# A change to a kernel

A Trainium2 kernel in raw Bass. Each change is traced through the code before it is run; then its result is given, and at the end why.

## The inputs

From the reference program:

~~~python
D_MODEL = 1024
BATCH = 1
SEQ = 1024
DEPTH = 1
D_MIX = D_MODEL
RET_HEADS = 8
RET_HEAD_DIM = 64
RET_WIDTH = RET_HEADS * RET_HEAD_DIM
RET_CHUNK = 128
ROPE_BASE = 10000.0
DSA_HEADS = 8
DSA_HEAD_DIM = 64
DSA_WIDTH = DSA_HEADS * DSA_HEAD_DIM
DSA_LATENT = 128
IDX_HEADS = 8
IDX_DIM = 64
IDX_TOPK_MAX = 256
Q_BLOCK = 128
PLE_DIM = 256
D_FF = -(-8 * D_MODEL // (3 * 256)) * 256
EPS = 1e-6
IN_COLS = 4 * RET_WIDTH + DSA_WIDTH + DSA_LATENT + IDX_HEADS * IDX_DIM + IDX_DIM + IDX_HEADS
kernel_name = "hymba_style_retention_dsa_hybrid"
_drawn_inputs = setup_inputs
def setup_inputs(seed: int = 0) -> dict:
    key = jax.random.key(seed)
    ks = jax.random.split(key, 24)
    f32 = jnp.float32
    def nrm(k, shape, fan_in):
        return jax.random.normal(k, shape, f32) * (fan_in ** -0.5)
    def gain(k, shape):
        return 1.0 + 0.02 * jax.random.normal(k, shape, f32)
    def bias(k, shape):
        return 0.02 * jax.random.normal(k, shape, f32)
    L = DEPTH
    x = jax.random.normal(ks[0], (BATCH, SEQ, D_MODEL), f32)
    p = jax.random.normal(ks[1], (DEPTH, BATCH, SEQ, PLE_DIM), f32)
    offsets = jax.random.randint(ks[2], (BATCH, 1), 0, 1024, dtype=jnp.int32)
    positions = offsets + jnp.arange(SEQ, dtype=jnp.int32)[None, :]
    return {
        "x": x,
        "p": p,
        "positions": positions,
        "pre_mix_g": gain(ks[3], (L, D_MODEL)),
        "w_in": nrm(ks[4], (L, D_MODEL, IN_COLS), D_MODEL),
        "ret_norm_g": gain(ks[5], (L, RET_HEADS, RET_HEAD_DIM)),
        "ret_norm_b": bias(ks[6], (L, RET_HEADS, RET_HEAD_DIM)),
        "kv_norm_g": gain(ks[7], (L, DSA_LATENT)),
        "idx_k_norm_g": gain(ks[8], (L, IDX_DIM)),
        "idx_k_norm_b": bias(ks[9], (L, IDX_DIM)),
        "w_uk": nrm(ks[10], (L, DSA_HEADS, DSA_HEAD_DIM, DSA_LATENT), DSA_HEAD_DIM),
        "w_uv": nrm(ks[11], (L, DSA_HEADS, DSA_LATENT, DSA_HEAD_DIM), DSA_LATENT),
        "w_out": nrm(ks[12], (L, D_MIX, D_MODEL), D_MIX),
        "post_mix_g": gain(ks[13], (L, D_MODEL)),
        "pre_ffn_g": gain(ks[14], (L, D_MODEL)),
        "w_ffn_gate": nrm(ks[15], (L, D_MODEL, D_FF), D_MODEL),
        "w_ffn_up": nrm(ks[16], (L, D_MODEL, D_FF), D_MODEL),
        "w_ffn_down": nrm(ks[17], (L, D_FF, D_MODEL), D_FF),
        "post_ffn_g": gain(ks[18], (L, D_MODEL)),
        "w_ple_up": nrm(ks[19], (L, PLE_DIM, D_MODEL), PLE_DIM),
        "w_ple_gate": nrm(ks[20], (L, D_MODEL, D_MODEL), D_MODEL),
        "ple_norm_g": gain(ks[21], (L, D_MODEL)),
    }
def setup_inputs(seed=0):
    import zlib
    import numpy as np
    out = dict(_drawn_inputs(seed))
    spreads = {}
    factors = {'ret_norm_g': 20.082,
     'ret_norm_b': 19.814,
     'kv_norm_g': 5.943,
     'idx_k_norm_g': 3.347,
     'idx_k_norm_b': 3.91,
     'post_mix_g': 3.679,
     'pre_ffn_g': 3.819,
     'post_ffn_g': 19.524,
     'ple_norm_g': 23.85}
    for name, (base, spread) in spreads.items():
        noise = np.random.default_rng([zlib.crc32(name.encode()), seed]).standard_normal(out[name].shape)
        drawn = base * np.exp(spread * noise) if base else spread * noise
        out[name] = __import__('jax').numpy.asarray(drawn.astype(out[name].dtype))
    for name, factor in factors.items():
        out[name] = (out[name] * factor).astype(out[name].dtype)
    return out
~~~

## The kernel

This version passes the check below. Parts that the changes do not touch are left out, as marked.

~~~python
from contextlib import ExitStack
import numpy as np
import concourse.bass as bass
from concourse import mybir
F32 = mybir.dt.float32
F32R = mybir.dt.float32r
I32 = mybir.dt.int32
ALU = mybir.AluOpType
ACT = mybir.ActivationFunctionType
AX = mybir.AxisListType
P = 128
S = 1024
D = 1024
RT = S // P
KT = D // P
H = 8
HD = 64
NP = H // 2
# ... lines 19 to 42 left out
    return np.tile(inv_freq, (P, 1)), np.eye(P, dtype=np.float32), scales
# ... lines 44 to 48 left out
def build(nc, x, p, positions, pre_mix_g, w_in, ret_norm_g, ret_norm_b, kv_norm_g, idx_k_norm_g,
# ... lines 50 to 55 left out
    def sb(name, shape, at, dt=F32):
# ... lines 57 to 75 left out
    at = 0
# ... lines 77 to 91 left out
    AQ = sb("aq", [P, NP, S], 148)
# ... lines 93 to 133 left out
    QST = [sb(f"qst{i}", [P, H, P], a, F32R) for i, a in enumerate((72, 60))]
# ... lines 135 to 210 left out
    names = """a_sq v_var p_rs v_xn t_xt a_xh v_xl v_ang a_trig a_whi v_qlo a_kh v_kl p_wlo t_unit a_ev
        v_link p_link v_nrm p_nrs t_nt a_nt t_ix a_rl v_acc p_caus v_mask p_tri p_rot
        t_rb a_rb t_sc a_st p_st t_ro a_o a_silu p_zero v_lnv p_lnr v_y t_yr a_yrt
# ... lines 214 to 217 left out
        load_retg load_pn t_kb a_qhi p_gm st_x1 t_m0 a_m0 mix_sum load_mx p_yl v_yl v_wol a_yrh""".split()
# ... lines 219 to 257 left out
    HALF = (slice(0, HD), slice(HD, P))
# ... lines 259 to 339 left out
    WT_AT = dict(zip(list(range(3, 2 * FH - 2, 2)) + [2 * FH - 2, 2 * FH - 1], WT_ORDER))
# ... lines 341 to 365 left out
    def _(sp):
# ... lines 367 to 445 left out
        sp.wait_ge(s["p_zero"], 6)
# ... lines 447 to 562 left out
    def _(pe):
# ... lines 564 to 600 left out
        def unit(g):
            c, u = divmod(g, KT)
            if g >= 2:
                pe.wait_ge(s["a_ev"], g - 1)
                if g >= KT + 2:
                    pe.wait_ge(s["v_qlo"], min(g - 1 - KT, KT))
# ... lines 607 to 641 left out
                pe.wait_ge(s["a_rb"], n - 1)
            if ret_pair_due(n - RAHEAD - 1) is not None:
                pe.wait_ge(s["a_yrt"], ret_pair_due(n - RAHEAD - 1) + 1)
            rp, o = RP[hp % 2], bank(n % 2)
            pe.transpose(o[:, 0:P], rp[:, r, 0:P], ID)
            m = pe.transpose(o[:, P:2 * P], rp[:, r, P:2 * P], ID)
            if r < RT - 1:
                if 1 <= n <= RAHEAD:
                    keep_clock(6, 4)
                if n >= 1:
                    pe.wait_ge(s["a_rb"], n)
                v01 = rp[:, r, RV:RV + 384].rearrange("p (h c) -> p h c", h=2)[:, :, 0:HD]
                m = pe.matmul(bank(7, P), rp[:, r, P:2 * P], v01, start=(r == 0), stop=True, skip_group_check=(r > 0))
            m.then_inc(s["t_rb"], 1)
        def scores(n):
            hp, r = divmod(n, RT)
            pe.wait_ge(s["a_rb"], n + 1)
            if n >= 2:
                pe.wait_ge(s["a_st"], n - 1)
            for h in range(2):
                j = slice(HD * h, HD * h + HD)
                qk = QKT[hp % 2]
                m = pe.matmul(bank(2 + 2 * (n % 2) + h, P), qk[j, r, P:2 * P], qk[j, r, 0:P],
                              start=True, stop=True)
            m.then_inc(s["t_sc"], 1)
        def ret_out(n):
            hp, r = divmod(n, RT)
            pe.wait_ge(s["p_st"], n + 1)
            if n == 0:
                pe.wait_ge(s["p_zero"], 4)
            if n >= 1:
                pe.wait_ge(s["a_o"], n)
            o = bank(6, P)
            pe.matmul(o, QKT[hp % 2][:, r, 0:P], RST[hp % 2][:, r, :], start=True, stop=False)
            for h in range(2):
                m = pe.matmul(o, ST[n % 3][:, h * P:(h + 1) * P], RP[hp % 2][:, r, RV + h * P:RV + (h + 1) * P],
                              start=False, stop=(h == 1))
            m.then_inc(s["t_ro"], 1)
        def ret_transpose(hp):
            pe.wait_ge(s["v_y"], hp + 1)
            pe.wait_ge(s["a_rb"], min((hp + 2) * RT + YR_LAG + RAHEAD + 1, NP * RT))
            for r in range(RT):
                m = pe.transpose(pair(0)[:, r * P:(r + 1) * P], Y[:, r, :], ID)
            m.then_inc(s["t_yr"], 1)
        for n in range(RAHEAD):
            pair_bank(n)
        for n in range(NP * RT + RO_LAG):
            if n + RAHEAD < NP * RT:
                pair_bank(n + RAHEAD)
            if n < NP * RT:
                scores(n)
            if n >= RO_LAG:
                ret_out(n - RO_LAG)
            if ret_pair_due(n) is not None:
                ret_transpose(ret_pair_due(n))
        def tp_free(use):
            if tp_at[use] >= 1:
                pe.wait_ge(s["a_tp"], tp_at[use])
        def ms_free(use):
            a, v = ms_read(ms_at[use])
            if a:
                pe.wait_ge(s["a_ms"], a)
            if v:
                pe.wait_ge(s["v_ms"], v)
        def head_keys(h):
            if h == 0:
                pe.wait_ge(s["load_wuk"], 16 * 2)
                pe.wait_ge(s["a_nt"], 1)
            if h < 4:
                pe.wait_ge(s["a_m0"], RT // 2 + h + 1)
            else:
                pe.wait_ge(s["v_kl"], 1 + 1 + (0, 2, 1, 4)[h - 4])
            for k0 in range(0, S, 512):
                m = pe.matmul(pair(KEYS_PAIR[h])[:, k0:k0 + 512], WUK[:, h, :, :].rearrange("p j d -> p (j d)"),
                              CKVT[:, k0:k0 + 512], start=True, stop=True)
            m.then_inc(s["t_kb"], 1)
# ... lines 718 to 724 stand in the diff
                keep_clock(7, 12 if t == 2 else 3)
            if t >= 2:
                pe.wait_ge(s["v_lm"], t - 1)
            keys = (b + 1) * P
            qz = query_zeros(b)
            for k0 in range(0, keys, 512):
                k1 = min(k0 + 512, keys)
                o = pair(t % 2)[:, k0:k1]
                pe.matmul(o, QST[b % 2][:, h, :], KEYS_HI[h][:, k0:k1], start=True, stop=False)
                m = pe.matmul(o, qz[:, h, :], KEYS_LO[h // 2][:, k0:k1], start=False, stop=True)
            m.then_inc(s["t_lg"], 1)
        def prob_transposes(t):
            b = t // H
            tp_free(("tr", t))
            pe.wait_ge(s["a_ex"], t + 1)
            for j in range(b + 1):
                m = pe.transpose(pair(2)[:, j * P:(j + 1) * P], LM[t % 3][:, j * P:(j + 1) * P], ID)
            m.then_inc(s["t_tp"], 1)
        def prob_values(t):
            b, h = divmod(t, H)
            pe.wait_ge(s["a_tp"], tp_at[("tr", t)] + 1)
            if t % 4 == 0 and t >= 4:
                pe.wait_ge(s["a_ots"], t // 4)
            for j in range(b + 1):
                m = pe.matmul(bank(6)[:, (h % 4) * P:(h % 4 + 1) * P], CKV[:, j, :], PT[t % 2][:, j * P:(j + 1) * P],
                              start=(j == 0), stop=(j == b))
            m.then_inc(s["t_pv"], 1)
        def head_values(g):
            pe.wait_ge(s["a_ots"], g + 1)
            if g == 0:
                pe.wait_ge(s["load_wuk"], 16 * (2 + H))
            ms_free(("y", g))
            for hh in range(4):
                m = pe.matmul(bank(7)[:, hh // 2 * P:(hh // 2 + 1) * P], OTS[g % 2][:, hh * P:(hh + 1) * P],
                              WUV[:, 4 * (g % 2) + hh, :], start=(hh % 2 == 0), stop=(hh % 2 == 1))
            m.then_inc(s["t_ms"], 1)
        def y_transposes(b):
            ms_free(("yt", b))
            for k in range(NP):
                m = pe.transpose(bank(7)[:, k * P:(k + 1) * P], YD[:, k * P:(k + 1) * P], ID)
            m.then_inc(s["t_ms"], 1)
        def pair_outputs_transposes(hp):
            pe.wait_ge(s["v_y"], hp + 1)
            if hp == NP - 2:
                pe.wait_ge(s["a_st"], NP * RT)
            else:
                pe.wait_ge(s["a_nt"], 1)
            for r in range(RT):
                m = pe.transpose(pair(YR_PAIR[hp])[:, r * P:(r + 1) * P], Y[:, r, :], ID)
                if r == RT - 1 or r == 3 and hp == NP - 1:
                    m.then_inc(s["t_yr"], 1)
        def retention_mix(b, ks):
            if 0 in ks:
                if b == 0:
                    pe.wait_ge(s["v_wol"], NP)
                    pe.wait_ge(s["p_yl"], 2 * (NP - 2))
                elif b == 1:
                    pe.wait_ge(s["a_o"], NP * RT)
                elif b == 3:
                    pe.wait_ge(s["v_yl"], 2)
                elif b >= 4:
                    pe.wait_ge(s["a_m0"], b - 3)
            if b == 0 and 2 in ks:
                pe.wait_ge(s["p_yl"], 2 * (NP - 1))
            if b == 0 and NP - 1 in ks:
                pe.wait_ge(s["v_yl"], 1)
            rs = slice(b * P, (b + 1) * P)
            for k in ks:
                for dh in range(2):
                    ds = slice(dh * 512, (dh + 1) * 512)
                    m = mm3(pair(MIX_PAIR[b])[:, ds], YRH[k][:, rs], YRL[k][:, rs], WOH[:, k, ds], WOL[:, k, ds],
                            k == 0, k == ks[-1], 0 not in ks)
            if NP - 1 in ks:
                m.then_inc(s["t_m0"], 1)
        def out_projection(b, dh):
            if dh == 0:
# ... lines 801 to 1025 left out
    def _(act):
# ... lines 1027 to 1051 left out
        def evacuate(g):
# ... lines 1053 to 1056 left out
            if c == 1:
                for h, j in enumerate(HALF):
                    ins = sc.copy(QS[j, 2 * m + h, query_cols(g)], bank(g % 2, unit_width(g))[j, :])
            elif c == 6:
                ins = sc.copy(AQ[:, m, half * 512:(half + 1) * 512], o)
            elif c == 0:
                ins = sc.copy(AC[:, u, :], o[:, 0:SMALL])
            else:
                n, hp = g - 2 * KT, c - 2
                if n == 0:
                    act.wait_ge(s["p_zero"], 2)
# ... lines 1068 to 1111 left out
        def read_pair_bank(n):
            hp, r = divmod(n, RT)
            act.wait_ge(s["t_rb"], n + 1)
            if r == 0 and hp < 2:
                act.wait_ge(s["p_zero"], 3 + hp)
# ... lines 1117 to 1119 left out
            if r < RT - 1:
                for h, j in enumerate(HALF):
# ... lines 1122 to 1174 left out
        def query_hi(b):
# ... lines 1176 to 1180 left out
            q = QST[b % 2][:, :, :].rearrange("p (m h) c -> p m h c", h=2)
            if b >= 1:
                query_hi_alone(b)
            for h, j in enumerate(HALF):
                ins = sc.copy(q[j, :, h, :], AQ[j, :, b * P:(b + 1) * P])
            ins.then_inc(s["a_qhi"], 1)
        def query_hi_alone(b):
            act.wait_ge(s["p_zero"], 5 if b == 0 else 7 if b < RT - 1 else 8)
            q = query_zeros(b).rearrange("p (m h) c -> p m h c", h=2)
            for h, j in enumerate(HALF):
                sc.copy(q[j, :, h, :], AQ[j, :, b * P:(b + 1) * P])
# ... lines 1192 to 1279 left out
                    act.wait_ge(s["v_gl"], 1)
                elif g == G0 + 1:
                    act.wait_ge(st_h[0], hidden_stored(0))
                    act.wait_ge(s["v_hs"], 4)
                else:
                    act.wait_ge(s["t_gu"], gu_at(g - 2, 4))
                sc.copy(UH[slot][:, :, :], RAWS[slot][:, 1, 4:KT, :]).then_inc(s["a_gh"], 1)
        def silu_gate(f, half):
            n = PROLOGUE.index((f, half))
            act.wait_ge(s["t_gu"], n + 1)
            if n in (1, 3):
                act.wait_ge(s["v_ht"], n)
            sc.activation(SG[half][:, :], bank(4 * f + 2 * half), ACT.Silu).then_inc(s["a_sg"], 1)
        def first_term(g):
            act.wait_ge(s["t_gu"], gu_at(g, 1))
            if g > G0:
                act.wait_ge(s["v_ht"], ev_at[("c21", g - 1)])
            sc.copy(S1B[:, :], bank(g % 2)).then_inc(s["a_sg"], 1)
        def silu_first(g):
            act.wait_ge(s["t_gu"], gu_at(g, 2))
            act.wait_ge(s["v_ht"], ev_at[("h1", g - 1)] if g > G0 else 4)
            sc.activation(SG[0][:, :], bank(g % 2), ACT.Silu).then_inc(s["a_sg"], 1)
        def silu_second(g):
            act.wait_ge(s["v_ht"], ev_at[("c12", g)])
            sc.activation(U2B[:, :], U2B[:, :], ACT.Silu).then_inc(s["a_sg"], 1)
        def first_gate_hi(j):
            act.wait_ge(load_wr[0], 32)
            ins = sc.copy(WH[0][:, j, :, :], WR0[j][:, :, :])
            if j == 1:
                ins.then_inc(s["a_gh"], 1)
        def read_retention_mix(b):
            act.wait_ge(s["t_m0"], b + 1)
            if b >= 2:
                act.wait_ge(st_m0[b % 2], 16 * (b // 2))
            sc.copy(M0S[b % 2][:, :], pair(MIX_PAIR[b])).then_inc(s["a_m0"], 1)
        act.wait_ge(s["t_nt"], 2)
        act.wait_ge(s["v_y"], NP - 1)
        sc.copy(CKVT[:, :], pair(0)).then_inc(s["a_nt"], 1)
        read_ret(NP - 2)
        read_ret(NP - 1)
        query_hi(0)
        for b in range(RT):
            read_retention_mix(b)
        for h in range(H):
            if h == 3:
                query_hi_alone(0)
            head_keys_hi(h)
        for t in range(STEPS + TAIL):
            if at_block(t, 9) not in (None, RT - 1):
                mix_square(at_block(t, 9))
            if at_block(t, 8) == RT - 1:
                mix_square(RT - 1)
            if t == STEPS + 7:
                second_gate_hi()
            if at_late(t, SQ_LAG - 1 if t < STEPS else SQ_LAG) is not None:
                ffn_square(at_late(t, SQ_LAG - 1 if t < STEPS else SQ_LAG))
            if 1 <= t <= STEPS:
                exponent(t - 1)
            if at_block(t, 8) not in (None, RT - 1):
                read_mix(at_block(t, 8))
            if at_late(t - 1, FT_LAG) is not None and at_late(t - 1, FT_LAG) < RT - 1:
                read_ffn_rows(at_late(t - 1, FT_LAG))
            if at_block(t, 7) == RT - 1:
                read_mix(RT - 1)
            if 2 <= t <= STEPS + 1:
                read_probs(t - 2)
            if at_block(t, 6) is not None:
                read_y(at_block(t, 6))
            if at_half(t, 3) is not None:
                read_latent(at_half(t, 3))
            if t % H == 4 and t // H + 1 < RT:
                query_hi(t // H + 1)
            if at_late(t, FT_LAG) == RT - 1:
                read_ffn_rows(RT - 1)
                if t == STEPS + FT_LAG - 1:
                    silu_gate(0, 0)
# ... lines 1356 to 1362 stand in the diff
        for k in range(KT):
            if k == 0:
                act.wait_ge(s["st_x1"], 16 * RT)
                act.wait_ge(s["fn_made"], RT)
                act.wait_ge(s["a_tp"], len(tp_use))
            rows_hi(1, k)
        sum_rows_hi(1)
        sum_rows_hi(2)
        silu_gate(1, 0)
        sum_rows_hi(3)
        weights_hi(2, 0)
        silu_gate(0, 1)
        sum_rows_hi(4)
        weights_hi(2, 1)
        weights_hi(2, 2)
        silu_gate(1, 1)
        def down_hi(n):
            i = n % DRING
            act.wait_ge(load_dr[i], 32 * (n // DRING + 1))
            if n < 4:
                act.wait_ge(s["t_gu"], gu_at(FT - 2, 3))
                act.wait_ge(s["v_ws"], sums_at(FT - 1, 4))
            elif n < DRING:
                act.wait_ge(s["t_gu"], GU_ALL)
            else:
                act.wait_ge(s["t_dn"], dn_at(n - DRING))
            sc.copy(AH[i][:, :], RWA[i][:, :]).then_inc(s["a_dhh"], 1)
            sc.copy(BH[i][:, :], RWB[i][:, :]).then_inc(s["a_dhh"], 1)
        def store_hidden(g):
            phi, j = divmod(g, 2)
            act.wait_ge(s["v_ht"], ev_at[("hidden", g, 1) if g < 2 else ("h2", g)])
            src = HBP[j][:, :, :] if phi == 0 else HB[phi % 2][j]
            act.dma_start(h_dram[tile_of(g)], src).then_inc(st_h[phi % 2], 16)
        def store_row_sums(phi):
            act.wait_ge(s["v_hs"], 4 * (phi + 1))
            act.wait_ge(st_h[phi % 2], hidden_stored(phi))
            for j in range(2):
                act.dma_start(hs_dram[phi, j], HB[phi % 2][j]).then_inc(st_h[phi % 2], 16)
        def store_down_sums(phi):
            act.wait_ge(s["v_wt"], 4 * (WT_ORDER.index(phi) + 1))
            for i, b in enumerate((11, 12, 22, 21)):
                act.dma_start(wt_dram[phi, i], WT[b][:, :]).then_inc(s["move_wt"], 16)
        for g in range(2):
            store_hidden(g)
        for g in range(G0, FT):
            if g > G0:
                silu_second(g - 1)
            first_term(g)
            if g == G0:
                store_row_sums(0)
            else:
                store_hidden(g - 1)
            if g + 1 < FT:
                for part in range(3):
                    weights_hi(g + 1, part)
            else:
                for n in range(4):
                    down_hi(n)
            silu_first(g)
            if g in ROW_SUMS_AT:
                store_row_sums(ROW_SUMS_AT[g])
            if g in WT_AT:
                store_down_sums(WT_AT[g])
        silu_second(FT - 1)
        def square_into(use, src, col):
            if sq_at[use] >= 2:
                act.wait_ge(s["a_sqs"], sq_at[use] - 1)
            junk = JK2 if src.shape[1] == 512 else JF
            sc.activation(junk[:, :], src, ACT.Square, accum_out=SMF[:, col:col + 1]).then_inc(s["a_sqs"], 1)
        def square_half(dh, r):
            if dh == 0 and r < 4:
                act.wait_ge(s["a_fo"], 4 + r + 1)
            elif dh == 0:
                act.wait_ge(s["v_fo"], 12 + (r - 4) + 1)
            elif r < 4:
                act.wait_ge(s["v_fo"], 16 + r + 1)
# ... lines 1439 to 1504 left out
    def _(dve):
        v = nc.vector
        made = [0]
        def link(ins):
            made[0] += 1
            ins.then_inc(s["v_link"], 1)
            dve.wait_ge(s["v_link"], made[0])
# ... lines 1512 to 1517 left out
        def x_lo(r):
            dve.wait_ge(s["a_xh"], r + 1)
            rs = slice(r * P, (r + 1) * P)
            v.tensor_tensor(XTL[:, :, rs], pair(1 + r % 2).rearrange("p (k c) -> p k c", k=KT),
                            XTH[:, :, rs].bitcast(F32), ALU.subtract).then_inc(s["v_xl"], 1)
        def query_lo(g):
            dve.wait_ge(s["a_ev"], g + 1)
            for h, (j, i) in enumerate(zip(HALF, HALF[::-1])):
                q = QS[:, 2 * (g % 4) + h, query_cols(g)]
                ins = v.tensor_tensor(q[i, :], bank(g % 2, unit_width(g))[j, :], q[j, :].bitcast(F32), ALU.subtract)
            ins.then_inc(s["v_qlo"], 1)
        def rotation_angles():
# ... lines 1530 to 1535 left out
            link(v.tensor_scalar(ANK[:, :, :], ANK[:, :, :], MAGIC, None, ALU.subtract))
# ... lines 1537 to 1542 left out
            link(v.tensor_tensor(flat[1], flat[0], flat[1], ALU.subtract))
# ... lines 1544 to 1560 left out
        def key_norms(step):
            if step == 0:
# ... lines 1563 to 1567 left out
                link(v.tensor_tensor(NXM[:, :, :], ak, over(cols["mu"], HD), ALU.subtract))
# ... lines 1569 to 1589 left out
            elif step == 6:
                dve.wait_ge(s["a_kh"], 1)
                v.tensor_tensor(KL[:, :], pair(1), KH[:, :].bitcast(F32), ALU.subtract).then_inc(s["v_kl"], 1)
# ... lines 1593 to 1643 left out
        def ret_center(hp):
# ... lines 1645 to 1651 left out
            link(v.tensor_tensor(o16, o16, cols["ssn"].unsqueeze(2).to_broadcast([P, 2 * RT, HD]), ALU.subtract))
# ... lines 1653 to 1669 left out
        def last_ret_lo():
            for half in range(2):
                rs = slice(half * 512, (half + 1) * 512)
                dve.wait_ge(s["a_yrt"], NP + half)
                v.tensor_tensor(YRL[NP - 1][:, rs], pair(YR_PAIR[NP - 1])[:, rs], YRH[NP - 1][:, rs].bitcast(F32),
                                ALU.subtract).then_inc(s["v_yl"], 1)
        def out_weights_lo(k):
            dve.wait_ge(s["a_whi"], LAST + k + 1)
            v.tensor_tensor(WOL[:, k, :], WOR[:, k, :], WOH[:, k, :].bitcast(F32), ALU.subtract)\
# ... lines 1679 to 1699 left out
        def query_parts(b):
            dve.wait_ge(s["a_qhi"], b + 1)
            q = QST[b % 2][:, :, :].rearrange("p (m h) c -> p m h c", h=2)
            for h, (j, i) in enumerate(zip(HALF, HALF[::-1])):
                ins = v.tensor_tensor(q[i, :, h, :], AQ[j, :, b * P:(b + 1) * P], q[j, :, h, :].bitcast(F32), ALU.subtract)
            ins.then_inc(s["v_qlo"], 1)
        def head_keys_lo(h):
            dve.wait_ge(s["a_kh"], 1 + h + 1)
            j = HALF[h % 2]
            v.scalar_tensor_tensor(KEYS_LO[h // 2][j, :], pair(KEYS_PAIR[h])[j, :], HD ** -0.5,
                                   KEYS_HI[h][j, :].bitcast(F32), ALU.mult, ALU.subtract).then_inc(s["v_kl"], 1)
        last_ret_lo()
        query_parts(0)
# ... lines 1713 to 1749 left out
            v.tensor_tensor(MXS[:, :], MXA[:, :], MXS[:, :], ALU.add).then_inc(s["mix_sum"], 1)
# ... lines 1751 to 1759 left out
        def rows_lo(half, k):
# ... lines 1761 to 1764 left out
            v.tensor_tensor(FTL[:, k, rs], FTR[:, k, rs], FTH[half][:, k, :].bitcast(F32), ALU.subtract)\
             .then_inc(s["v_ftl"], 1)
        def second_gate_lo():
            dve.wait_ge(s["a_gh"], 2)
            v.tensor_tensor(WL[1][:, :, :, :], RAWS[1][:, :, :, :], WH[1][:, :, :, :].bitcast(F32),
                            ALU.subtract).then_inc(s["v_gl"], 1)
        def first_gate_lo():
            dve.wait_ge(s["a_gh"], 1)
            for j in range(2):
                ins = v.tensor_tensor(WL[0][:, j, :, :], WR0[j][:, :, :], WH[0][:, j, :, :].bitcast(F32), ALU.subtract)
# ... lines 1775 to 1784 left out
        def sum_row(i, part):
            if i == 1 and part < 2:
# ... lines 1787 to 1793 left out
                ins = v.tensor_tensor(TS[1][:, :, cs], second_rows(K0, cs), FTH[0][:, K0, cs].bitcast(F32), ALU.subtract)
            elif i == 1:
                dve.wait_ge(s["v_ts"], 3)
                ins = v.tensor_tensor(TS[1][:, :, :], TS[1][:, :, :], FTL[:, K0, 0:512].bitcast(F32), ALU.subtract)
            elif i == 3:
                cs = (EARLY_COLS, LATE_COLS)[part]
                ins = v.tensor_tensor(TS[3][:, :, cs], second_rows(K1, cs), second_rows(K0, cs), ALU.subtract)
            elif i == 2:
                dve.wait_ge(s["v_ts"], 5)
                ins = v.tensor_tensor(TS[2][:, :, :], second_rows(K1, slice(0, 512)), TS[1][:, :, :], ALU.subtract)
            elif part == 0:
                dve.wait_ge(s["v_ts"], 6)
                ins = v.tensor_tensor(TS[4][:, :, :], FTH[0][:, K1, :].bitcast(F32), TS[2][:, :, :], ALU.subtract)
            else:
                dve.wait_ge(s["v_ts"], 7)
                ins = v.tensor_tensor(TS[4][:, :, :], TS[4][:, :, :], FTL[:, K1, 0:512].bitcast(F32), ALU.add)
            ins.then_inc(s["v_ts"], 1)
        def sum_rows_lo(i):
            dve.wait_ge(s["a_fth"], 2 * KT + i)
            dve.wait_ge(s["v_ts"], 8)
            v.tensor_tensor(TL[i][:, :, :], TS[i][:, :, :], TH[i][:, :, :].bitcast(F32), ALU.subtract)\
             .then_inc(s["v_tl"], 1)
        def weight_sums(g):
            raw, ss = RAWS[g % 2], SS[g % 2]
            a11, a12, a21, a22 = raw[:, 0, K0, :], raw[:, 0, K1, :], raw[:, 1, K0, :], raw[:, 1, K1, :]
            dve.wait_ge(load_wr[g % 2], weights_landed(g))
            if g == G0:
                dve.wait_ge(s["t_pv"], STEPS)
            elif g == G0 + 1:
                dve.wait_ge(s["t_gu"], 4)
            else:
                dve.wait_ge(s["t_gu"], gu_at(g - 2, 3))
            v.tensor_tensor(ss[:, 0, :, :], a21, a22, ALU.add).then_inc(s["v_ws"], 1)
            v.tensor_tensor(ss[:, 2, :, :], a11, a21, ALU.subtract).then_inc(s["v_ws"], 1)
            dve.wait_ge(s["v_ws"], sums_at(g, 1))
            v.tensor_tensor(ss[:, 1, :, :], ss[:, 0, :, :], a11, ALU.subtract).then_inc(s["v_ws"], 1)
            dve.wait_ge(s["v_ws"], sums_at(g, 3))
            v.tensor_tensor(ss[:, 3, :, :], a12, ss[:, 1, :, :], ALU.subtract).then_inc(s["v_ws"], 1)
        def weights_lo(g, part):
            slot = g % 2
            dve.wait_ge(s["a_gh"], split_at(g, part))
            dve.wait_ge(s["v_ws"], sums_at(g, 4))
            lo, raw, hi = ((GL[slot][:, :, :], RAWS[slot][:, 0, :, :], GH[slot][:, :, :]),
                           (SSL[slot][:, :, :, :], SS[slot][:, :, :, :], SSH[slot][:, :, :, :]),
                           (UL[slot][:, :, :], RAWS[slot][:, 1, K1, :], UH[slot][:, :, :]))[part]
            v.tensor_tensor(lo, raw, hi.bitcast(F32), ALU.subtract).then_inc(s["v_gl"], 1)
        def after(name, g):
            dve.wait_ge(s["v_ht"], ev_at[(name, g)])
        def row_half(name, g):
            a, b, c = bank(g % 2), bank(2 + g % 2), bank(4 + g % 2)
            s1, u2, phi = S1B[:, :], U2B[:, :], g // 2
            hb1, hb2 = (HB[phi % 2][g % 2][:, half, :] for half in range(2))
            if name == "u2":
                dve.wait_ge(s["t_gu"], gu_at(g, 6))
                dve.wait_ge(s["a_sg"], sg_at[("s1", g)])
                if g > G0:
                    after("h2", g - 1)
                ins = v.tensor_tensor(u2, c, s1, ALU.add)
            elif name == "u3":
                dve.wait_ge(s["t_gu"], gu_at(g, 7))
                if g == G0:
                    dve.wait_ge(st_h[0], hidden_stored(0))
                    dve.wait_ge(s["v_hs"], 4)
                else:
                    after("c22", g - 1)
                ins = v.tensor_tensor(U3B[:, :], c, s1, ALU.add)
            elif name == "c22":
                after("u3", g)
                if phi >= 2:
                    dve.wait_ge(st_h[phi % 2], sums_stored(phi - 2))
                ins = v.tensor_tensor(hb2, b, U3B[:, :], ALU.add)
            elif name == "c21":
                dve.wait_ge(s["t_gu"], gu_at(g, 4))
                ins = v.tensor_tensor(hb1, c, s1, ALU.add)
            elif name == "h1":
                after("c21", g)
                dve.wait_ge(s["a_sg"], sg_at[("sg1", g)])
                ins = v.tensor_tensor(hb1, hb1, SG[0][:, :], ALU.mult)
            elif name == "c12":
                dve.wait_ge(s["t_gu"], gu_at(g, 3))
                after("u2", g)
                ins = v.tensor_tensor(u2, b, u2, ALU.add)
            else:
                dve.wait_ge(s["a_sg"], sg_at[("sg2", g)])
                after("c22", g)
                ins = v.tensor_tensor(hb2, hb2, u2, ALU.mult)
            ins.then_inc(s["v_ht"], 1)
# ... lines 1881 to 1888 stand in the diff
                sum_row(1, 0)
            if at_block(t, ADD_LAG) == RT - 1:
                dve.wait_ge(s["mix_sum"], at_block(t, ADD_LAG) + 1)
                scale_mix(at_block(t, ADD_LAG))
                add_mix(at_block(t, ADD_LAG))
                if at_block(t, ADD_LAG) == RT - 1:
                    sum_row(3, 0)
            if at_block(t, FN_LAG) == RT - 1:
                ffn_norm(at_block(t, FN_LAG))
            if STEPS - H <= t < STEPS:
                rows_lo(0, t - (STEPS - H))
            if t == STEPS:
                first_gate_lo()
            if t == STEPS + 7:
                second_gate_lo()
            if t == STEPS + FT_LAG - 1:
                hidden(0, 0)
            for _ in range(rounds_beside(t)):
                next_round()
            if at_block(t, 7) == RT - 1:
                add_retention_mix(RT - 1)
        assert not beside
        sum_row(1, 1)
        sum_row(3, 1)
        for k in range(4):
            rows_lo(1, k)
        sum_row(1, 2)
        sum_row(2, 0)
        for k in range(4, KT):
            rows_lo(1, k)
        hidden(1, 0)
        sum_row(4, 0)
        sum_row(4, 1)
        weight_sums(2)
        sum_rows_lo(2)
        weights_lo(2, 0)
        sum_rows_lo(1)
        hidden(0, 1)
        sum_rows_lo(3)
        weights_lo(2, 1)
        sum_rows_lo(4)
        weights_lo(2, 2)
        hidden(1, 1)
        def row_sums(phi):
            a, o = ((HBP[0], HBP[1]) if phi == 0 else HB[phi % 2]), HB[phi % 2]
            if phi == 0:
                dve.wait_ge(s["v_ht"], len(PROLOGUE))
                dve.wait_ge(s["t_gu"], len(PROLOGUE))
            else:
                dve.wait_ge(st_h[phi % 2], hidden_stored(phi))
            v.tensor_tensor(o[1][:, 1, :], a[0][:, 1, :], a[1][:, 1, :], ALU.add).then_inc(s["v_hs"], 1)
            dve.wait_ge(s["v_hs"], 4 * phi + 1)
            v.tensor_tensor(o[0][:, 1, :], a[0][:, 0, :], a[0][:, 1, :], ALU.subtract).then_inc(s["v_hs"], 1)
            dve.wait_ge(s["v_hs"], 4 * phi + 2)
            v.tensor_tensor(o[0][:, 0, :], o[1][:, 1, :], a[0][:, 0, :], ALU.subtract).then_inc(s["v_hs"], 1)
            dve.wait_ge(s["v_hs"], 4 * phi + 3)
            v.tensor_tensor(o[1][:, 0, :], a[1][:, 0, :], o[0][:, 0, :], ALU.subtract).then_inc(s["v_hs"], 1)
        def down_sums(phi):
            dve.wait_ge(s["move_wt"], wt_landed(phi))
            base_ = 4 * WT_ORDER.index(phi)
            for i, (o, a, b) in enumerate(((11, 12, 11), (12, 22, 12), (22, 22, 11), (21, 21, 22))):
                if i:
                    dve.wait_ge(s["v_wt"], base_ + i)
                v.tensor_tensor(WT[o][:, :], WT[a][:, :], WT[b][:, :], ALU.subtract).then_inc(s["v_wt"], 1)
        row_sums(0)
        def down_lo(n):
            i = n % DRING
            for j, (lo, raw, hi) in enumerate(((AL, RWA, AH), (BL, RWB, BH))):
                dve.wait_ge(s["a_dhh"], 2 * n + j + 1)
                v.tensor_tensor(lo[i][:, :], raw[i][:, :], hi[i][:, :].bitcast(F32), ALU.subtract)\
                 .then_inc(s["v_dhl"], 1)
        for g in range(G0, FT):
            if g > G0:
                row_half("c12", g - 1)
            if g > G0:
# ... lines 1964 to 2023 left out
        def x2_lo(i):
            dve.wait_ge(s["a_x2h"], i + 1)
            v.tensor_tensor(X2L[i % 2][:, :, :], pair(2 + i % 2).rearrange("p (k c) -> p k c", k=KT),
                            X2H[i % 2][:, :, :].bitcast(F32), ALU.subtract).then_inc(s["v_x2l"], 1)
        for n in range(4, DSTEPS):
# ... lines 2029 to 2031 left out
            if n == 10:
                dve.wait_ge(s["a_wgh"], 1)
                v.tensor_tensor(WUL[:, :, :], WUR[:, :, :], WUH[:, :, :].bitcast(F32), ALU.subtract)\
                 .then_inc(s["v_wgl"], 1)
            if n in (14, 15):
                dve.wait_ge(s["a_pth"], n - 14 + 1)
                v.tensor_tensor(PTL[:, n - 14, :], PTR[:, n - 14, :], PTH[:, n - 14, :].bitcast(F32), ALU.subtract)\
# ... lines 2039 to 2045 left out
            if n - 3 in GATE_STEP:
                k = GATE_STEP.index(n - 3)
                dve.wait_ge(s["a_wgh"], k + 2)
                v.tensor_tensor(WG[:, k, 1, :], WGR[:, k, 1, :], WG[:, k, 0, :].bitcast(F32), ALU.subtract)\
# ... lines 2050 to 2106 left out
    def _(pool):
        g_ = nc.gpsimd
        made = [0]
        def link(ins):
            made[0] += 1
            ins.then_inc(s["p_link"], 1)
            pool.wait_ge(s["p_link"], made[0])
        def rsqrt(dst, src):
            n = src.shape[1]
            return g_.tensor_tensor(dst, src, cols["half"][:, 0:n], ALU.pow)
        def w_lo(n):
# ... lines 2118 to 2120 left out
            g_.tensor_tensor(WBL[c % 2][:, k, 0:w], RAW[raw_slot(n)][:, 0:w], WBH[c % 2][:, k, 0:w].bitcast(F32),
                             ALU.subtract).then_inc(s["p_wlo"], 1)
        link(g_.memset(cols["half"], -0.5))
# ... lines 2124 to 2134 left out
                w_lo(r + 4)
        link(g_.memset(TRI[:, :], 0.0))
        g_.affine_select(out=TRI[:, P:2 * P], in_=TRI[:, P:2 * P], compare_op=ALU.is_ge, fill=MASKED, base=0,
                         pattern=[[-1, P]], channel_multiplier=1).then_inc(s["p_tri"], 1)
        for n in range(KT + 4, 3 * KT):
            if n == 2 * KT + 3:
                pool.wait_ge(s["v_nrm"], 1)
                rsqrt(cols["rsn"], cols["vn"]).then_inc(s["p_nrs"], 1)
            w_lo(n)
        pool.wait_ge(s["v_nrm"], 3)
        for i in range(2):
            g_.memset(STG[i][:, RV:RG_], 0.0).then_inc(s["p_zero"], 1)
        def causal(b):
            pool.wait_ge(s["v_acc"], H * (b - B0 + 1))
            diag = SC[b - B0][:, b * P:(b + 1) * P]
            g_.affine_select(out=diag, in_=diag, compare_op=ALU.is_ge, fill=NONCAUSAL if b > B0 else -NONCAUSAL, base=0,
                             pattern=[[-1, P]], channel_multiplier=1).then_inc(s["p_caus"], 1)
        def rotate(n):
            r = n % RT
            st = STG[n % 2]
            pool.wait_ge(s["a_ev"], 2 * KT + n + 1)
            if n == 0:
                pool.wait_ge(s["a_trig"], 2)
            else:
                pool.wait_ge(s["p_rot"], n)
            x8 = st[:, 0:256].rearrange("p (g c) -> p g c", c=32)
            x4, a4, b4 = (a.rearrange("p (g a c) -> p g a c", a=2, c=32) for a in (st[:, 0:256], RT1[:, :], RT2[:, :]))
            cos8 = COS[:, r, :].unsqueeze(1).to_broadcast([P, 8, 32])
            sin4 = SIN[:, r, :].unsqueeze(1).to_broadcast([P, 4, 32])
            g_.tensor_tensor(RT1[:, :].rearrange("p (g c) -> p g c", c=32), x8, cos8, ALU.mult)
            g_.tensor_tensor(b4[:, :, 0, :], x4[:, :, 1, :], sin4, ALU.mult)
            link(g_.tensor_tensor(b4[:, :, 1, :], x4[:, :, 0, :], sin4, ALU.mult))
            g_.tensor_tensor(x4[:, :, 0, :], a4[:, :, 0, :], b4[:, :, 0, :], ALU.subtract)
            g_.tensor_tensor(x4[:, :, 1, :], a4[:, :, 1, :], b4[:, :, 1, :], ALU.add).then_inc(s["p_rot"], 1)
        for g in range(2 * KT, LAST):
            if g + KT < LAST:
                w_lo(g + KT)
            if g < 6 * KT:
                rotate(g - 2 * KT)
            for n in items(g):
                if n % H == H - 1:
                    causal(B0 + n // H)
        def causal_scores(n):
            pool.wait_ge(s["a_st"], n + 1)
            st = ST[n % 3][:, :].rearrange("p (h i) -> p h i", h=2)
            g_.affine_select(out=st, in_=st, compare_op=ALU.is_ge, fill=0.0, base=0,
                             pattern=[[0, 2], [1, P]], channel_multiplier=-1).then_inc(s["p_st"], 1)
        def ret_lo(hp, half):
            pool.wait_ge(s["a_yrh"], hp + 1)
            rs = slice(half * 512, (half + 1) * 512)
            g_.tensor_tensor(YRL[hp][:, rs], YRT[hp][:, rs], YRH[hp][:, rs].bitcast(F32), ALU.subtract)\
              .then_inc(s["p_yl"], 1)
        pool.wait_ge(s["t_unit"], LAST)
        for i in range(2):
            g_.memset(RST[i][:, :, :], 0.0).then_inc(s["p_zero"], 1)
        for n in range(NP * RT):
            hp, r = divmod(n, RT)
            causal_scores(n)
            if r == 5 and hp >= 1:
                pool.wait_ge(s["v_lnv"], hp)
                rsqrt(cols["rsn"], cols["vn"]).then_inc(s["p_lnr"], 1)
            if n in YR_LO_AT:
                ret_lo(*divmod(YR_LO_AT.index(n), 2))
        for half in range(2):
            ret_lo(NP - 2, half)
        pool.wait_ge(s["v_lnv"], NP)
        rsqrt(cols["rsn"], cols["vn"]).then_inc(s["p_lnr"], 1)
        def clear_queries(b):
            g_.memset(query_zeros(b).bitcast(F32), 0.0).then_inc(s["p_zero"], 1)
        pool.wait_ge(s["t_m0"], RT)
        clear_queries(0)
        g_.memset(WUV[:, :, :], 0.0).then_inc(s["p_zero"], 1)
        clear_queries(1)
        def row_scale(dst, v, ss, b):
            g_.tensor_scalar(cols[v][:, b:b + 1], cols[ss][:, b:b + 1], 1.0 / D, EPS, ALU.mult, ALU.add)\
              .then_inc(s["p_link"], 1)
# ... lines 2211 to 2216 stand in the diff
                pool.wait_ge(s["a_tp"], tp_at[("mx", b)] + 1)
                pool.wait_ge(s["load_mx"], 16 * (b + 1))
                if b == 0:
                    pool.wait_ge(s["load_gain"], 32)
                g_.tensor_tensor(MXS[:, :], MXA[:, :], MXS[:, :], ALU.add).then_inc(s["mix_sum"], 1)
                pool.wait_ge(s["mix_sum"], b + 1)
                g_.tensor_tensor(MXA[:, :], MXS[:, :], GPO[:, :], ALU.mult).then_inc(s["p_gm"], 1)
            pool.wait_ge(s["a_mss"], b + 1)
            row_scale("rsm", "vm", "ssm", b).then_inc(s["p_mr"], 1)
            if b < RT - 1:
                pool.wait_ge(s["p_mr"], b + 1)
                pool.wait_ge(s["p_gm"], b + 1)
                link(g_.tensor_scalar(MXA[:, :], MXA[:, :], cols["rsm"][:, b:b + 1], 1.0, ALU.mult, ALU.mult))
                pool.wait_ge(load_xr[b % 2], 16 * (b // 2 + 1))
                g_.tensor_tensor(xr, xr, MXA[:, :], ALU.add).then_inc(s["x1_made"], 1)
                pool.wait_ge(s["x1_made"], b + 1)
# ... lines 2233 to 2238 stand in the diff
                pool.wait_ge(s["p_fr"], b + 1)
                g_.tensor_scalar(FN[:, :], FN[:, :], cols["rsf"][:, b:b + 1], 1.0, ALU.mult, ALU.mult)\
                  .then_inc(s["fn_made"], 1)
            if b == 3:
                pool.wait_ge(s["v_lm"], H * 5)
                clear_queries(RT - 1)
        def out_rsqrt(i):
            r = ROWS_IN_TURN[i]
            pool.wait_ge(s["v_wv"], i + 1)
            rsqrt(SMF[:, 24 + r:25 + r], SMF[:, 16 + r:17 + r]).then_inc(s["p_wr"], 1)
        for i in range(4):
            out_rsqrt(i)
        for i in range(RT):
            pool.wait_ge(s["v_uv"], i + 1)
            r = ROWS_IN_TURN[i]
            rsqrt(SMF[:, 48 + r:49 + r], SMF[:, 40 + r:41 + r]).then_inc(s["p_ur"], 1)
            if i + 4 < RT:
                out_rsqrt(i + 4)
    ctx.close()
_INS = ["x", "p", "positions", "pre_mix_g", "w_in", "ret_norm_g", "ret_norm_b", "kv_norm_g", "idx_k_norm_g",
        "idx_k_norm_b", "w_uk", "w_uv", "w_out", "post_mix_g", "pre_ffn_g", "w_ffn_gate", "w_ffn_up",
        "w_ffn_down", "post_ffn_g", "w_ple_up", "w_ple_gate", "ple_norm_g"]
def kernel(**inputs):
    import concourse.bacc as bacc
    from concourse.bass_utils import run_bass_kernel_spmd
    nc = bacc.Bacc("TRN2", target_bir_lowering=False, num_devices=1)
    arrays, args = {}, []
    inv_freq, small, scales = shape_tables()
    for name, a in [(n, inputs[n]) for n in _INS] + [("inv_freq", inv_freq), ("small_tab", small), ("scale_tab", scales)]:
        if name in ("p", "w_uk"):
            a = np.swapaxes(a, 2, 3)
        a = np.ascontiguousarray(a)
        arrays[f"in_{name}"] = a
        args.append(nc.dram_tensor(f"in_{name}", a.shape, mybir.dt.from_np(a.dtype), kind="ExternalInput").ap())
    args.append(nc.dram_tensor("out_0", (1, S, D), F32, kind="ExternalOutput").ap())
    args.append(nc.dram_tensor("x1_rows", (S, D), F32, kind="Internal").ap())
    args.append(nc.dram_tensor("ret_rows", (NP, S, RW), F32, kind="Internal").ap())
    args.append(nc.dram_tensor("hidden_rows", (FT, P, 2, S // 2), F32, kind="Internal").ap())
    args.append(nc.dram_tensor("hidden_sums", (FT // 2, 2, P, 2, S // 2), F32, kind="Internal").ap())
    args.append(nc.dram_tensor("down_sums", (FT // 2, 4, P, D // 2), F32, kind="Internal").ap())
    args.append(nc.dram_tensor("mix_rows", (S, D), F32, kind="Internal").ap())
    build(nc, *args)
    r = run_bass_kernel_spmd(nc, [arrays], core_ids=[0])
    return r.results[0]["out_0"]
~~~

## The check

Each version is built for the chip and then run in the instruction-level simulator with its race detector on. The run must end, and the outputs must be finite and agree with the reference within bounds. A version can fail by a data race, a semaphore race, a deadlock, NaN or inf, wrong values, a read of memory that it has not written, or a refusal by the build. The simulator fills memory that was never written with NaN and refuses most reads of bytes that still belong to an earlier tile.

## Change 1, to the kernel above

~~~diff
--- before.py
+++ after.py
@@ -718,7 +718,7 @@
         def logits(t):
             b, h = divmod(t, H)
             if h == 0:
-                pe.wait_ge(s["v_qlo"], KT + b + 1)
+                pe.wait_ge(s["v_qlo"], KT + 1 + 2 * b)
             if t < 3:
                 pe.wait_ge(s["v_kl"], 1 + (4, 6, 8)[t])
             if 2 <= t < H:
@@ -1356,7 +1356,7 @@
             if STEPS - H <= t < STEPS:
                 if t == STEPS - H:
                     act.wait_ge(s["a_tp"], tp_at[("ft", RT // 2 - 1)] + 1)
-                    act.wait_ge(s["v_qlo"], KT + RT)
+                    act.wait_ge(s["v_qlo"], KT + 1 + 2 * (RT - 1))
                 rows_hi(0, t - (STEPS - H))
                 if t >= STEPS - 2:
                     first_gate_hi(t - (STEPS - 2))
@@ -1881,8 +1881,6 @@
         for t in range(STEPS + TAIL):
             if t < STEPS:
                 mask_logits(t)
-            if t % H == 5 and t // H + 1 < RT:
-                query_parts(t // H + 1)
             if at_half(t, 5) is not None:
                 read_head_values(at_half(t, 5))
             if at_block(t, 8) == RT - 1:
@@ -2211,6 +2209,16 @@
             made[0] += 1
             pool.wait_ge(s["p_link"], made[0])
             return rsqrt(cols[dst][:, b:b + 1], cols[v][:, b:b + 1])
+        def query_low(b):
+            pool.wait_ge(s["a_qhi"], b + 1)
+            q = QST[b % 2][:, :, :].rearrange("p (m h) c -> p m h c", h=2)
+            for h, (j, i) in enumerate(zip(HALF, HALF[::-1])):
+                ins = g_.tensor_tensor(q[i, :, h, :], AQ[j, :, b * P:(b + 1) * P], q[j, :, h, :].bitcast(F32), ALU.subtract)
+                ins.then_inc(s["v_qlo"], 1)
+                pool.wait_ge(s["v_qlo"], KT + 2 * b + h)
+        pool.wait_ge(s["p_zero"], 7)
+        query_low(1)
+        query_low(2)
         for b in range(RT):
             xr = XR[b % 2][:, :]
             if b < RT - 1:
@@ -2233,6 +2241,9 @@
                 if b >= 1:
                     pool.wait_ge(s["t_tp"], tp_at[("ft", b - 1)] + 1)
                 link(g_.tensor_tensor(FN[:, :], xr, GPF[:, :], ALU.mult))
+            if b + 3 < RT:
+                pool.wait_ge(s["p_link"], made[0])
+                query_low(b + 3)
             pool.wait_ge(s["a_fss"], b + 1)
             row_scale("rsf", "vf", "ssf", b).then_inc(s["p_fr"], 1)
             if b < RT - 1:
~~~

### Trace

1. The hunks in order.
   - PE `logits`: the wait on `v_qlo` at h == 0 becomes `KT + 1 + 2 * b`.
   - Activation, t = STEPS - H: the wait becomes `KT + 1 + 2 * (RT - 1)`.
   - Vector loop: `query_parts(t // H + 1)` is removed. It wrote `QST[b % 2]`, read `AQ`, waited on `a_qhi` and incremented `v_qlo`.
   - Pool: `query_low(b)` is defined. A wait `p_zero >= 7` and the calls `query_low(1)`, `query_low(2)` stand before the block loop.
   - Pool, inside the loop: a wait on `p_link` and `query_low(b + 3)` stand after the `FN` multiply and before the `a_fss` wait.

2. Counts of `v_qlo`. `query_lo` on Vector gives KT = 8 increments. `query_parts(0)` stays and makes 9. PE at b = 0 waits for 8 + 1 + 0 = 9. `query_low(1)` makes 10 and waits for `KT + 2*1 + 0` = 10, then makes 11 and waits for 11. PE at b = 1 waits for 11. `query_low(4)` starts from 15, makes 16 and 17, and PE waits for 17. `query_low(7)` makes 22 and 23, and both PE and Activation wait for 23. Calls 1 and 2, then b + 3 for b = 0..4, give 3..7, so each block is covered once. The early `unit` waits are capped at KT. All counts agree.

3. Can increments from two engines meet one wait? Pool's first increment follows `a_qhi >= 2`, that is `query_hi(1)` at t = 4. Activation has passed `read_retention_mix`, the head keys and the early exponents by then. PE passes its wait for 9 before `logits(0)`, and the probabilities that Activation reads at t = 4 come from those logits. The ninth increment is therefore ordered before the tenth. `query_low(2)` needs `query_hi(2)` at t = 12, after `exponent(11)`, which needs logits of block 1 and hence PE's wait for 11. `query_low(3)` needs t = 20, after PE's wait for 13 at t = 16. The same spacing holds up to block 7 (t = 52, against PE's wait for 21 at t = 48). No wait can be met by another set of increments.

4. The `p_zero` wait. `STG` gives 2, `RST` gives 2, `clear_queries(0)` 5, `WUV` 6, `clear_queries(1)` 7. All are Pool's own earlier instructions, so the value is reached without another engine, and it holds before the first new call.

5. The data of `query_low`. For h = 0, j is partitions 0-63 and i is 64-127. It reads `AQ[j]` and `q[j, :, 0, :]` and writes `q[i, :, 0, :]`. For h = 1 the halves swap and index 1 is used. Input and output columns are the same for one h but on other partitions; the two h regions are disjoint. The high halves are written by Activation and ordered by `a_qhi`. The formula is the one removed from Vector, so the values stay. Both tensor inputs start in one quadrant and all operands are SBUF, so the PSUM ban on GpSimd is not touched. `F32R` output from a Pool subtract already occurs in `ret_lo`.

6. The output starts 64 partitions away from the inputs, on Pool. The Trainium skill's GPSIMD page says core k works on its own 16 partitions for ordinary compute; it gives no start-partition rule that forbids a shifted output. Its warning is about a Pool instruction that reads what another core wrote in the preceding one. Here h = 1 reads `q[64:128, :, 1, :]`, written by Activation, and a wait on `v_qlo` follows each instruction. That hazard closes; whether the shift itself is accepted has no printed line against it and remains a small risk.

7. Does PE read complete queries? At b = 1 the wait for 11 needs both Pool halves, and these follow `a_qhi >= 2`, so Activation's high parts and, by its program order, `query_hi_alone` are covered too. Reuse of `QST[b % 2]`: the lines of `query_hi` that guard it are left out, but they precede `a_qhi`, and Pool starts after that increment. Pool's write for block b is therefore behind whatever protects Activation's write for block b.

8. Reuse of `AQ` at the end. Activation waits for 23 before `rows_hi(0, 0)`, so all Pool reads are done. Vector's `rows_lo` at that step follows Activation through the lo/hi chain (its wait line is left out). Vector's later writes in the tail, such as `sum_row(1, 0)`, come after the last masks; these follow `logits(56)`, which needs 23.

9. Is a cycle possible at the two leading calls? Pool waits for `query_hi(2)` at t = 12 before it begins mix block 0. Block 0 has its last head at t = 7, and `read_mix` and `mix_square` lie 8 and 9 steps later by `at_block`, about t = 15 and 16. Activation reaches t = 12 before any consumer of Pool's block 0 work. This closes.

10. Inside the loop, `query_low(b + 3)` needs `query_hi(b + 3)` at t = 8b + 20, and `fn_made` for b now stands behind it. For b = 0 that is t = 20, for b = 3 t = 44, for b = 4 t = 52. Activation at t = 8b + 20 needs logits up to 8b + 19 and transposes up to 8b + 18. A cycle needs PE to transpose `FN` of block b before those steps. That step is about 8b + 7 + `FT_LAG`, shifted by `at_late`; both definitions are left out. The printed limit is only that block 3's transposes are read before t = 56. With a lag of 13 or more nothing is circular. A shorter one would close the cycle; no printed line shows one.

11. The opposite direction: PE needs `query_low(b + 3)` at t = 8b + 24. Pool gets there after `a_mss` for b (Activation, about t = 8b + 16) and after the `FN` transposes of block b - 1 (about 8b - 1 + `FT_LAG`). For b = 4, 23 is needed at t = 56, and the transposes of block 3 are already required by then. `clear_queries(RT - 1)` follows `query_low(6)` (t = 44) and `v_lm >= 40`, before `query_hi(7)` at t = 52. These close.

12. The added `p_link` wait repeats the value that `link` has just awaited. It is met at once.

13. Weighing. Counts, values, buffer order and semaphore order all hold. The riskiest new access is Pool's write of `QST`, closed by `a_qhi` before it and by PE's `KT + 1 + 2 * b` after it. What remains is the unseen transpose lag, which could give a deadlock, and the partition shift on Pool. The forecast is that the version passes.

Verdict before the run: it passes the check (chance of passing: 69 in 100).

### Result

The version passed the check. It also gave the right result on a Trainium2 chip.

## Why change 1 passed

A near version failed with a data race:

~~~text
RaceCondition: Serialization hazard (Pool instruction with Q7 core 0 reading SBUF partitions 64-79 then Pool instruction with Q7 core 4 reading SBUF partitions 64-79): the earlier instruction is Pool instruction #292 and engine Pool is only synchronized with Pool instructions through #290 when the current instruction issues; two Q7 cores both reading, or both writing, the same 16 SBUF partitions at the same time can corrupt data and hang the Pool engine (seen on trn2 hardware). Make the Pool engine wait for the earlier instruction's completion before it issues the current one.
Earlier instruction:
[cut]
~~~

From that version to this one:

~~~diff
--- before.py
+++ after.py
@@ -2216,4 +2216,6 @@
                 ins = g_.tensor_tensor(q[i, :, h, :], AQ[j, :, b * P:(b + 1) * P], q[j, :, h, :].bitcast(F32), ALU.subtract)
                 ins.then_inc(s["v_qlo"], 1)
+                pool.wait_ge(s["v_qlo"], KT + 2 * b + h)
+        pool.wait_ge(s["p_zero"], 7)
         query_low(1)
         query_low(2)
@@ -2241,4 +2243,5 @@
                 link(g_.tensor_tensor(FN[:, :], xr, GPF[:, :], ALU.mult))
             if b + 3 < RT:
+                pool.wait_ge(s["p_link"], made[0])
                 query_low(b + 3)
             pool.wait_ge(s["a_fss"], b + 1)
~~~

The version could most easily have broken where half-width Pool instructions meet full-width ones. In `query_low`, `h = 1` reads `AQ` and `q` from partition 64, and cores are counted from the operand's start. Core 0 therefore reads partitions 64-79. In a 128-partition Pool instruction, core 4 reads them.

The message states the deciding rule: two cores reading, or both writing, the same 16 partitions at once need a completion wait between them. The Trainium skill's GPSIMD page warns only of reading what another core wrote. It adds that completion does not hold back the next Pool instruction.

The near version incremented `v_qlo`, but Pool never waited for it. Instruction #292, with core 0 on 64-79, is likely an `h = 1` subtract. Pool was synchronized only through #290. The later instruction is likely a full-width one such as the `MXS` add or `row_scale`, but the cut message does not name it.

Now `pool.wait_ge(s["v_qlo"], KT + 2 * b + h)` waits for `KT + 2 * b + 1` after the second half, so that subtract has completed before Pool goes on. `pool.wait_ge(s["p_zero"], 7)` does the same for the earlier memsets before `query_low(1)`. A version without that wait alone was not run.

The trace in hindsight. The forecast was right. Steps 2, 3 and 7 decided the semaphore and data order, and their counts recompute: 9, 11, 17 and 23.

Step 6 applied "core k works on its own 16 partitions" to an operand starting at 64. There core 0 serves 64-79. It tested only a read of another core's write, so two cores reading the same partitions was never examined. Step 4 treated the `p_zero` wait only as a value that is reached, missing its ordering role. Step 13 named `a_qhi` and PE's wait as the closing lines and omitted Pool's own `v_qlo` wait.

Step 10 rested on the left-out `FT_LAG` and `at_late`. The result settles both that deadlock doubt and the partition shift.

To carry over. When half-width work is moved to Pool beside full-width Pool instructions, map cores to partitions from each operand's start. Check for a completion wait wherever two different cores would read, or both write, the same 16 partitions, even if no data depends on it.
